# A change to a kernel

A Trainium2 kernel in raw Bass. Each change is traced through the code before it is run; then its result is given, and at the end why.

## The inputs

From the reference program:

~~~python
D_MODEL = 2048
BATCH = 1
SEQ = 256
DEPTH = 2
HEAD_DIM = 128
N_MIX_HEADS = D_MODEL // HEAD_DIM
N_ATTN_HEADS = 3 * N_MIX_HEADS // 4
N_SGU_GROUPS = N_MIX_HEADS - N_ATTN_HEADS
SGU_GROUP = HEAD_DIM
ATTN_WIDTH = N_ATTN_HEADS * HEAD_DIM
SGU_WIDTH = N_SGU_GROUPS * SGU_GROUP
MIX_IN = 3 * ATTN_WIDTH + 2 * SGU_WIDTH
CHUNK = 128
DILATED_BRANCHES = ((128, 1), (512, 4), (2048, 16))
BRANCH_BLOCK = 128
ROPE_THETA = 500000.0
ROPE_DIM = HEAD_DIM // 4
CONV_WIDTH = 3
D_FF = -(-8 * D_MODEL // (3 * 256)) * 256
N_EVEN = (DEPTH + 1) // 2
N_ODD = DEPTH // 2
EPS = 1e-6
kernel_name = "hybrid_dilated_attn_sgu_shortconv_adaln"
_drawn_inputs = setup_inputs
def setup_inputs(seed: int = 0) -> dict:
    key = jax.random.key(seed)
    ks = jax.random.split(key, 20)
    nrm = jax.random.normal
    f32 = jnp.float32
    d = D_MODEL
    x = nrm(ks[0], (BATCH, SEQ, d), f32)
    c = nrm(ks[1], (BATCH, d), f32)
    positions = (jnp.arange(SEQ, dtype=jnp.int32)[None, :]
                 + jax.random.randint(ks[2], (BATCH, 1), 0, 4096, dtype=jnp.int32))
    ada_w = nrm(ks[3], (DEPTH, d, 6 * d), f32) * (0.5 * d ** -0.5)
    ada_b = nrm(ks[4], (DEPTH, 6 * d), f32) * 0.02
    norm_mix = 1.0 + 0.02 * nrm(ks[5], (DEPTH, d), f32)
    norm_ffn = 1.0 + 0.02 * nrm(ks[6], (DEPTH, d), f32)
    ab_w_in = nrm(ks[7], (N_EVEN, d, MIX_IN), f32) * d ** -0.5
    sgu_w = nrm(ks[8], (N_EVEN, N_SGU_GROUPS, CHUNK, CHUNK), f32) * CHUNK ** -0.5
    sgu_b = 1.0 + 0.1 * nrm(ks[9], (N_EVEN, N_SGU_GROUPS, CHUNK), f32)
    ab_w_out = nrm(ks[10], (N_EVEN, ATTN_WIDTH + SGU_WIDTH, d), f32) * (ATTN_WIDTH + SGU_WIDTH) ** -0.5
    conv_w_in = nrm(ks[11], (N_ODD, d, 3 * d), f32) * d ** -0.5
    conv_w = nrm(ks[12], (N_ODD, CONV_WIDTH, d), f32) * CONV_WIDTH ** -0.5
    conv_w_out = nrm(ks[13], (N_ODD, d, d), f32) * d ** -0.5
    ffn_w_gate = nrm(ks[14], (DEPTH, d, D_FF), f32) * d ** -0.5
    ffn_w_up = nrm(ks[15], (DEPTH, d, D_FF), f32) * d ** -0.5
    ffn_w_down = nrm(ks[16], (DEPTH, D_FF, d), f32) * D_FF ** -0.5
    final_norm = 1.0 + 0.02 * nrm(ks[17], (d,), f32)
    return {"x": x, "c": c, "positions": positions, "ada_w": ada_w, "ada_b": ada_b,
            "norm_mix": norm_mix, "norm_ffn": norm_ffn, "ab_w_in": ab_w_in,
            "sgu_w": sgu_w, "sgu_b": sgu_b, "ab_w_out": ab_w_out,
            "conv_w_in": conv_w_in, "conv_w": conv_w, "conv_w_out": conv_w_out,
            "ffn_w_gate": ffn_w_gate, "ffn_w_up": ffn_w_up, "ffn_w_down": ffn_w_down,
            "final_norm": final_norm}
def setup_inputs(seed=0):
    import zlib
    import numpy as np
    out = dict(_drawn_inputs(seed))
    spreads = {}
    factors = {'norm_mix': 4.439, 'norm_ffn': 6.395, 'sgu_b': 4.6, 'final_norm': 2.832}
    for name, (base, spread) in spreads.items():
        noise = np.random.default_rng([zlib.crc32(name.encode()), seed]).standard_normal(out[name].shape)
        drawn = base * np.exp(spread * noise) if base else spread * noise
        out[name] = __import__('jax').numpy.asarray(drawn.astype(out[name].dtype))
    for name, factor in factors.items():
        out[name] = (out[name] * factor).astype(out[name].dtype)
    return out
~~~

## The kernel

This version passes the check below. Parts that the changes do not touch are left out, as marked.

~~~python
from contextlib import ExitStack
import numpy as np
import concourse.bass as bass
from concourse import mybir
F32 = mybir.dt.float32
F32R = mybir.dt.float32r
I32 = mybir.dt.int32
ALU = mybir.AluOpType
ACT = mybir.ActivationFunctionType
AX_X = mybir.AxisListType.X
P = 128
D = 2048
S = 256
KT = D // P
# ... lines 15 to 17 left out
COLS = 512
SCALE = float(P) ** -0.5
EPS = 1e-6
ROPE_DIM = 32
HALF = ROPE_DIM // 2
# ... lines 23 to 25 left out
HALF_PI = float(np.pi / 2)
SIN_MAX = 3.1415925
TWO_PI_A = 6.28125
TWO_PI_B = round((2 * np.pi - TWO_PI_A) * 2**19) / 2**19
TWO_PI_C = 2 * np.pi - TWO_PI_A - TWO_PI_B
# ... lines 31 to 33 left out
ADA_SLOTS = 6
ADA_COLS = 1024
SH_M, SC_M, G_M, SH_F, SC_F, G_F = range(6)
U_IN, U_OUT, U_F0, U_CI, U_CO, U_F1, U_END = 0, 44, 60, 192, 240, 256, 388
PIECES = 2 * U_END
# ... lines 39 to 44 left out
IN_UNITS = [(v, c, k) for v, (c, ks) in enumerate(VISITS) for k in ks]
LAST = {c: v for v, (c, ks) in enumerate(VISITS)}
UNIT_OF = {v: max(u for u, x in enumerate(IN_UNITS) if x[0] == v) for v in range(len(VISITS))}
VISIT_AT = {u: v for v, u in UNIT_OF.items()}
BEFORE = {v: w for v, (c, ks) in enumerate(VISITS) for w in range(v) if VISITS[w][0] == c}
SEEDED = [v for v in BEFORE if len(VISITS[v][1]) == 1]
KEPT = {c: n for n, c in enumerate((0, 3, 1, 4, 2, 5, 9, 10))}
FIRST_OF = {k: min(u for u, x in enumerate(IN_UNITS) if x[2] == k) for k in range(4)}
# ... lines 53 to 64 left out
GROUP_END = [sum(GROUP_UNITS[:g + 1]) - 1 for g in range(len(GROUP_UNITS))]
OUT_UNITS = ([(n, k) for k in (0, 1, 3, 2) for n in range(2)]
             + [(n, k) for n in range(2, 4) for k in range(4)])
OUT_LAST = {n: u for u, (n, k) in enumerate(OUT_UNITS)}
GROUP_END[G_OUT:G_OUT + 4] = [U_OUT + OUT_LAST[n] for n in range(4)]
GROUP_END[G_CI], GROUP_END[G_F1] = U_CI + 6, U_F1 + 6
CLOSING = {2 * u + 1: g for g, u in enumerate(GROUP_END)}
# ... lines 72 to 79 left out
    if c < F_VISITED:
        return G_F0 + 6 * F_VISITED + 2 * c
    return G_F0 + 6 * F_VISITED + 2 * c + (4 if c >= 6 else 0)
def chunk_frames(f, half):
    at = [{}, {}, {}]
    for i, c in enumerate(half):
        first = 6 * F_VISITED + 2 * c
        gate = 6 if f and c == 0 else 8 * i + 3
        for d, n in zip(at, (first, first + 1, first + 3) if visited(f, c) else (gate, 8 * i + 7, 8 * i + 9)):
            d[n] = c
# ... lines 90 to 100 stand in the diff
    return ADA[j][1] in (G_M, G_F)
def halves(j):
    return 1 if j in QUARTER_OF else 2
def cols_done(layer, which, n):
    j = ADA.index((layer, which, n))
    return COLS_BEFORE[j, halves(j) - 1] + 1
# ... lines 107 to 113 stand in the diff
def ada_to(u):
    for (u0, a0), (u1, a1) in zip(ADA_PACE, ADA_PACE[1:]):
        if u <= u1:
            return a0 + (a1 - a0) * (max(u, u0) - u0) // (u1 - u0)
SCORE_UNIT = (32, 33, 34, 35, 36, 37, 39, 40, 41, 42, 43, 44)
U_SG = 45
SCORE_AT = {u: n for n, u in enumerate(SCORE_UNIT)}
QK_TURNS = ((30, 0, 0, 0), (31, 0, 1, 0), (32, 0, 0, 1), (33, 0, 1, 1), (34, 1, 0, 0), (35, 1, 1, 0),
            (36, 1, 0, 1), (37, 1, 1, 1), (38, 2, 0, 0), (39, 2, 1, 0), (40, 2, 0, 1), (41, 2, 1, 1))
QK_TURNS = tuple(sorted(QK_TURNS))
QK_AT = {u: [b for b, q in enumerate(QK_TURNS) if q[0] == u] for u in range(U_SG + 2)}
QK_INDEX = {q[1:]: b for b, q in enumerate(QK_TURNS)}
# ... lines 126 to 132 stand in the diff
ADA_AT = {u: [(j, n) for j, at in ADA_REDUCE.items() for n, v in enumerate(at) if v == u] for u in range(U_END)}
REDUCED = [(q, 0) for q in range(QUARTERS)] + [r for u in range(U_END) for r in ADA_AT[u]]
RED_INDEX = {r: n for n, r in enumerate(REDUCED)}
ROWS_BEFORE = {r: sum(is_row(j) for j, n in REDUCED[:i]) for i, r in enumerate(REDUCED)}
COLS_BEFORE = {r: i - ROWS_BEFORE[r] for i, r in enumerate(REDUCED)}
RES = ([(G_OUT + n, n, t, n == 3) for n in range(4) for t in range(2)]
       + [(gate_group(0, 5) + 2 + n, n, t, False) for n in range(4) for t in range(2)]
       + [(gate_group(0, 10) + 2 + n, n, t, n == 3) for n in range(4) for t in range(2)]
       + [(G_CO + n, n, t, n == 3) for n in range(4) for t in range(2)]
       + [(gate_group(1, 5) + 2 + n, n, t, False) for n in range(4) for t in range(2)]
       + [(gate_group(1, 10) + 2 + n, n, t, n == 3) for n in range(4) for t in range(2)])
RES_GATE = ((0, G_M), (0, G_F), (0, G_F), (1, G_M), (1, G_F), (1, G_F))
R_OUT, R_F0, R_CO, R_F1 = 0, 8, 24, 32
BY_VE = [sum(r[3] for r in RES[:i]) for i in range(len(RES) + 1)]
# ... lines 147 to 165 left out
def reduced_by(u):
    done = [is_row(j) for v in range(u + 1) for j, n in ADA_AT[v]]
    return sum(done), len(done) - sum(done)
def heads_by(u):
    return sum(v + 4 <= u for v in SCORE_UNIT)
def acc_bank(g, t):
    return 2 * (g % 2) + t
def mod_column(layer, which, n):
    return 6 * KT * layer + KT * which + n
def decoder_kernel(nc, x_in, c_col, pos, ada_w, ada_b, g_mix, g_ffn, w_in, sgu_w, sgu_b, w_out,
                   conv_in, conv_w, conv_out, ff_gate, ff_up, ff_down, g_fin, freq_in, ident_in,
                   mask_in, out):
    with ExitStack() as ctx:
        def sb(name, shape, dt=F32):
            return ctx.enter_context(nc.sbuf_tensor(name, shape, dt))
# ... lines 181 to 183 left out
        sb("arena", [P, ARENA * 256])
        base = nc.sbuf_base - ARENA * 1024
        def at(name, kb, shape, dt=F32):
            return nc.alloc_sbuf_tensor_at(name, [P, *shape], dt, offset=base + kb * 1024)
# ... lines 188 to 190 left out
        mixed = at("mixed", 0, [KT, 2 * S], F32R)
# ... lines 192 to 209 left out
        gfin = at("gfin", 12, [D])
        act = at("act", 20, [24, 2 * S], F32R)
        x = sb("x", [P, 2, D])
        h = sb("h", [P, KT, 2 * S], F32R)
        final = nc.alloc_sbuf_tensor_at("final", [P, 8, COLS], F32, offset=nc.sbuf_base - KT * 2 * S * 4)
        raw = sb("raw", [P, RAW, 2, COLS])
        wlo = nc.alloc_sbuf_tensor_at("wlo", [P, RAW, 2, COLS], F32R, offset=nc.sbuf_base - RAW * 2 * COLS * 4)
        whi = [sb(f"whi{s}", [P, 2, COLS], F32R) for s in range(HIGH)]
        ada = sb("ada", [P, ADA_SLOTS, ADA_COLS])
        acc = sb("acc", [P, 2, ADA_COLS])
        acc_low = nc.alloc_sbuf_tensor_at("acc_low", [P, 2, ADA_COLS], F32R, offset=nc.sbuf_base - 2 * ADA_COLS * 4)
        grow = sb("grow", [P, D])
        grow_high = nc.alloc_sbuf_tensor_at("grow_high", [P, D], F32R, offset=nc.sbuf_base - D * 4)
        tmp = sb("tmp", [P, 2, COLS])
        junk = sb("junk", [P, COLS], mybir.dt.bfloat16)
        warm = sb("warm", [P, 4])
        mod = sb("mod", [P, 12 * KT])
# ... lines 227 to 233 stand in the diff
        ones = nc.alloc_sbuf_tensor_at("ones", [P, P], F32, offset=nc.sbuf_base - P * 4)
        ident = sb("ident", [P, P])
        sgub = sb("sgub", [P, GROUPS])
        freq = sb("freq", [P, HALF])
# ... lines 238 to 244 stand in the diff
        ms, std, rstd = (sb(n, [P, 2]) for n in ("ms", "std", "rstd"))
        mx, nmx, den, rden = (sb(n, [P, HEADS, 2]) for n in ("mx", "nmx", "den", "rden"))
        ps = ctx.enter_context(nc.psum_tensor("ps", [P, 8, COLS], F32))
        Q_BANK, S_BANK, P_BANK, O_BANK, ADA_BANK = 4, 5, 6, 7, 7
        raw_loaded = sems(" ".join(f"raw_loaded{s}" for s in range(RAW)))
        ada_loaded = sems(" ".join(f"ada_loaded{s}" for s in range(ADA_SLOTS)))
        x_loaded, const_loaded, c_loaded, gfin_loaded, out_stored = sems(
            "x_loaded const_loaded c_loaded gfin_loaded out_stored")
        hi_ready, lo_ready, piece_used = sems("hi_ready lo_ready piece_used")
        acc_done = sems("acc_done0 acc_done1")
        acc_free = sems("acc_free0 acc_free1 acc_free2 acc_free3")
        ada_step, ada_init, red_done, mod_done, row_done = sems("ada_step ada_init red_done mod_done row_done")
        pool_const, tril_ready, cact_ready, ang_step, trig_ready = sems(
            "pool_const tril_ready cact_ready ang_step trig_ready")
# ... lines 259 to 268 left out
        gelu_ready, mix_done, gated_ready, sg_turned, sg_hi, sg_ready = sems(
            "gelu_ready mix_done gated_ready sg_turned sg_hi sg_ready")
        y_turned, tap0, tap1, conv_ready = sems("y_turned tap0 tap1 conv_ready")
        gb_turned, cv_ready, cv_hi, cv_done = sems("gb_turned cv_ready cv_hi cv_done")
        act_turned, act_hi, act_ready = sems("act_turned act_hi act_ready")
        gained, out_ready, out_act = sems("gained out_ready out_act")
        N_CONST = 10
        def consumed(engine, v):
            if v in CLOSING:
                engine.wait_ge(acc_done[1], CLOSING[v] + 1)
# ... lines 279 to 286 stand in the diff
                if blocks == 4:
                    engine.wait_ge(hf_ready, BY_SA[k, i])
            else:
                engine.wait_ge(hf_ready, BY_SA[k, i] - 4 + blocks)
        def hf_of(k, i, m0, m1):
            return hfs[k][:, i % 3, P * m0:P * m1].rearrange("p (m t) -> p m t", m=m1 - m0)
        def h_of(k, i, m0, m1, low):
            t, q = TURNS[k][i]
            return h[:, 4 * q + m0:4 * q + m1, S * low + P * t:S * low + P * t + P]
# ... lines 296 to 305 stand in the diff
        def kept_of(c, t):
            return kept[:, KEPT[c], t, :] if c in KEPT else vtok[:, t, COLS * (c - 6):COLS * (c - 5)]
        def fkept_of(c, w):
            return fkept[:, 2 * (2 - c) + w] if c < 3 else fkept3[:, w]
        def whole(engine, c):
            for t in range(2):
                freed(engine, LAST[c], t)
        def freed(engine, g, t):
            engine.wait_ge(acc_free[acc_bank(g, t)], g // 2 + 1)
        def piece_of(v, k, n):
# ... lines 316 to 348 left out
                for k in range(8):
                    yield piece_of(conv_out, k, n)
            yield from feed_pieces(1)
        block = ctx.enter_context(nc.Block())
        @block.sync
        def _(sp):
            where = weight_pieces()
            def load_piece(v):
                if v >= RAW:
# ... lines 358 to 368 stand in the diff
            for a in range(ADA_SLOTS, KT):
                load_ada(a)
            for v in range(4):
                load_piece(v)
            for u in range(U_END):
                for v in (2 * u + 4, 2 * u + 5):
                    if v < PIECES:
                        load_piece(v)
                for a in range(ada_to(u - 1), ada_to(u)):
                    load_ada(a)
                if u == U_F1 + 8:
                    sp.wait_ge(h_ready, 32)
                    sp.dma_start(gfin[:, :], g_fin).then_inc(gfin_loaded, 16)
            for t, n in [(0, n) for n in (3, 0, 1, 2)] + [(1, n) for n in (2, 0, 3, 1)]:
                if t and n < 2:
                    sp.wait_ge(out_act, n + 1)
                else:
                    sp.wait_ge(out_ready, ((2, 3, 4, 1), (0, 0, 5, 6))[t][n])
                sp.dma_start(out[P * t:P * t + P, COLS * n:COLS * n + COLS], final[:, 4 * t + n, :]).then_inc(out_stored, 16)
            sp.wait_ge(out_stored, 8 * 16)
        @block.gpsimd
        def _(pool):
            def rope(i, kind):
# ... lines 392 to 398 left out
                nc.gpsimd.tensor_tensor(rb[:, :, :, 0:HALF], z[:, :, :, HALF:ROPE_DIM], sn[:, :, :, 0:HALF], ALU.mult)\
                    .then_inc(rope_step, 1)
                nc.gpsimd.tensor_tensor(rb[:, :, :, HALF:ROPE_DIM], z[:, :, :, 0:HALF], sn[:, :, :, HALF:ROPE_DIM],
                                        ALU.mult).then_inc(rope_step, 1)
                pool.wait_ge(rope_step, 3 * n + 3)
                nc.gpsimd.tensor_tensor(zz, ra[:, :, :, :], rb[:, :, :, :], ALU.add).then_inc(rope_ready, 1)
                pool.wait_ge(rope_ready, n + 1)
            def residual(r):
# ... lines 407 to 409 left out
                nc.gpsimd.tensor_tensor(xs, xs, tmp[:, r % 2, :], ALU.add).then_inc(x_pool, 1)
# ... lines 411 to 416 left out
            for u in range(U_F0):
# ... lines 418 to 421 left out
                for r, (g, n, t, on_ve) in enumerate(RES[:8]):
# ... lines 423 to 428 left out
        def _(sa):
# ... lines 430 to 434 left out
            def hi_next(u, half):
                if half:
                    row_high_part(u)
                if 2 * (u + 2) + half < PIECES:
                    hi_piece(2 * (u + 2) + half)
            def row_high_part(u):
                for j, n in ADA_AT.get(u + 1, ()):
                    if is_row(j):
                        gate = GATES.index(ADA[j][:2])
# ... lines 444 to 450 stand in the diff
                for j, n in ADA_AT[u]:
                    if is_row(j):
                        sa.wait_ge(red_done, RED_INDEX[j, n] + 1)
                        nc.scalar.activation(grow[:, row_columns(j, n)], ps[:, ADA_BANK, :], ACT.Copy).then_inc(row_done, 1)
            def evict(dst, g, t, func=ACT.Copy):
                sa.wait_ge(acc_done[t], g + 1)
                nc.scalar.activation(dst, ps[:, acc_bank(g, t), :], func).then_inc(acc_free[acc_bank(g, t)], 1)
            def seed(src, g, t, before):
                freed(sa, before, t)
                freed(sa, g - 2, t)
                nc.scalar.activation(ps[:, acc_bank(g, t), :], src, ACT.Copy).then_inc(seeded, 1)
# ... lines 462 to 473 left out
            def norm_std(k, t):
                sa.wait_ge(ms_ready, 2 * k + t + 1)
                nc.scalar.activation(std[:, t:t + 1], ms[:, t:t + 1], ACT.Sqrt, bias=eps[:, 0:1], scale=1.0 / D)\
# ... lines 477 to 484 left out
            def norm_scaled(k, i, layer, sh, blocks=range(4)):
# ... lines 486 to 488 left out
                sa.wait_ge(mod_done, norm_mod(k, layer, sh, q))
                if 8 * k + i >= 3:
                    sa.wait_ge(h_ready, 8 * k + i - 2)
                for m in blocks:
                    f = 4 * q + m
                    col = mod_column(layer, sh, f)
                    nc.scalar.activation(hfs[k][:, i % 3, P * m:P * m + P], ps[:, turn_bank(k, i, m), P * m:P * m + P], ACT.Identity,
                                         bias=mod[:, col:col + 1], scale=gsc[:, f:f + 1]).then_inc(hf_ready, 1)
# ... lines 497 to 511 left out
            def head_hi(n):
                m = SCORE_AT.get(n - 4)
                if m is not None:
                    sa.wait_ge(o_done, m + 1)
                    nc.scalar.activation(mixed[:, m, 0:S], ps[:, O_BANK, 0:S], ACT.Copy).then_inc(o_hi, 1)
            def norm_quarter(q):
                for i in (2 * q, 2 * q + 1):
                    if q:
                        norm_scaled(0, i, 0, SH_M)
                        norm_hi(0, i)
                    else:
                        norm_front(0, i, 0, SH_M)
# ... lines 524 to 558 left out
            def norm_first(u):
# ... lines 560 to 566 left out
                norm_back(1, 0, 0, SH_F)
# ... lines 568 to 572 left out
                norm_back(1, 1, 0, SH_F)
                for i in range(3, 5):
                    norm_xn(1, i)
            def feed(f, u0):
                u = u0
                for half in HALVES:
                    nd, nu = len(half), 8 * len(half)
                    silu_at, prod_at, turn_at = chunk_frames(f, half)
                    for n in range(nu + 4 * nd):
                        if u0 + (2 if f else 0) <= u + n < u0 + FEED_UNITS - 2:
                            hi_next(u + n, 0)
                            if n in silu_at:
                                c = silu_at[n]
                                for t in range(2):
                                    if c:
                                        freed(sa, gate_group(f, c - 1) + 1, t)
                                    evict(silu[:, t, :], gate_group(f, c), t, ACT.Silu)
# ... lines 590 to 598 left out
                            if f and u + n == u0 + 3:
                                norm_later(3, 1, SH_F, 3)
                            if u + n in F_TURNS:
                                q = F_TURNS[u + n]
                                for i in (2 * q, 2 * q + 1):
                                    norm_scaled(1, i, 0, SH_F)
# ... lines 605 to 609 left out
                                for t in range(2):
                                    sa.wait_ge(act_turned, 2 * (CHUNKS * f + c) + t + 1)
                                    k = 4 * (c - half[0])
                                    nc.scalar.activation(act[:, k:k + 4, P * t:P * t + P],
                                                         ps[:, 4 + t, :].rearrange("p (m t) -> p m t", m=4), ACT.Copy)\
                                        .then_inc(act_hi, 1)
                            keep_row(u + n)
                            if half[0] and n > nu + nd and (n - nu) % nd == 1:
                                r = (R_F0, R_F1)[f] + 8 + 2 * ((n - nu) // nd - 1)
                                square(r)
# ... lines 620 to 626 stand in the diff
                             (gain[:, 2:4, :], g_ffn), (cwt[:, :, :], conv_w), (ident[:, :], ident_in),
                             (mask[:, :], mask_in), (wst[:, :, :], sgu_w), (sgub[:, :], sgu_b)):
                sa.dma_start(dst, src).then_inc(const_loaded, 16)
            sa.wait_ge(pool_const, 2)
            sa.wait_ge(x_loaded, 16)
            for n in range(4):
                for t in range(2):
                    square_of(2 * n + t, n, t)
            norm_std(0, 0)
            norm_std(0, 1)
# ... lines 637 to 643 left out
            for n in range(U_SG + 2):
                v = VISIT_AT.get(n)
                hi_next(n, 0)
                for t in range(2):
                    if v is not None:
# ... lines 649 to 651 left out
                if n == TRIG_AT:
                    sa.wait_ge(ang_step, 12)
                    for dst, src, sign in ((cosf[:, :, 0:HALF], angc, 1.0), (cosf[:, :, HALF:ROPE_DIM], angc, 1.0),
                                           (sinf[:, :, 0:HALF], ang, -1.0), (sinf[:, :, HALF:ROPE_DIM], ang, 1.0)):
                        nc.scalar.activation(dst, src[:, :, :], ACT.Sin, scale=sign).then_inc(trig_ready, 1)
# ... lines 657 to 662 left out
                if m is not None:
                    sa.wait_ge(rden_done, m + 1)
                    for q, (a, b) in enumerate(((0, P), (P, 3 * P))):
                        nc.scalar.activation(prob[:, m % 2, a:b], prob[:, m % 2, a:b], ACT.Identity,
                                             scale=rden[:, m, q:q + 1]).then_inc(p_ready, 1)
                for b in QK_AT[n]:
                    _, i, kind, p = QK_TURNS[b]
# ... lines 670 to 675 left out
                if m is not None:
# ... lines 677 to 682 left out
                if m is not None:
                    sa.wait_ge(nmx_ready, m + 1)
                    for q, (a, b) in enumerate(((0, P), (P, 3 * P))):
# ... lines 686 to 704 left out
            norm_first(U_F0)
            feed(0, U_F0)
            norm(2, 1, SH_M, U_CI)
            for n in range(2, 51):
                u, g = U_CI + n, G_CI + n // 4
# ... lines 710 to 722 left out
                if n == 3:
                    norm_later(2, 1, SH_M, 3)
# ... lines 725 to 747 left out
            norm(3, 1, SH_F, U_F1)
            feed(1, U_F1)
# ... lines 750 to 758 left out
        def _(ve):
            def lo_piece(v):
                ve.wait_ge(hi_ready, v + 1)
                nc.vector.tensor_tensor(wlo[:, v % RAW], raw[:, v % RAW], whi[v % HIGH][:, :, :].bitcast(F32),
                                        ALU.subtract).then_inc(lo_ready, 1)
            def lo_next(u, half):
                if half:
                    row_low_part(u)
                if 2 * (u + 2) + half < PIECES:
                    lo_piece(2 * (u + 2) + half)
# ... lines 769 to 775 stand in the diff
                    col = mod_column(layer, which, 8 * n)
                    nc.vector.tensor_tensor(to.rearrange("p (m q) -> p m q", m=8),
                                            ident[:, :].unsqueeze(1).to_broadcast([P, 8, P]),
                                            adab[:, col:col + 8].unsqueeze(2).to_broadcast([P, 8, P]), ALU.mult)\
                        .then_inc(ada_init, 1)
                    ve.wait_ge(ada_init, sum(is_row(i) for i in range(j)) + 1)
                ve.wait_ge(ada_loaded[a % ADA_SLOTS], 16 * (a // ADA_SLOTS + 1))
                if k == 0 and not is_row(j):
# ... lines 784 to 790 stand in the diff
                for a in range(ada_to(u - 1), ada_to(u)):
                    ada_op(a)
            def row_low_part(u):
                for j, n in ADA_AT.get(u + 1, ()):
                    if is_row(j):
                        ve.wait_ge(row_hi, ROWS_BEFORE[j, n] + 1)
                        nc.vector.tensor_tensor(acc_low[:, j % 2, COLS * n:COLS * n + COLS],
                                                acc[:, j % 2, COLS * n:COLS * n + COLS], grow_high[:, row_columns(j, n)].bitcast(F32),
                                                ALU.subtract).then_inc(row_lo, 1)
            def keep_cols(j):
                ve.wait_ge(red_done, RED_INDEX[j, 0] + 1)
                of = ps[:, ADA_BANK, COLS - 8:COLS].rearrange("p (w f) -> p w f", w=2)
# ... lines 803 to 812 stand in the diff
                for j, n in ADA_AT[u]:
                    if j in QUARTER_OF:
                        keep_cols(j)
                        quarter_gain(j)
                    elif not is_row(j):
                        keep_turned(j, n)
            def quarter_gain(j):
                k, q = QUARTER_OF[j]
                col = mod_column(0, ADA[j][1] + 1, 4 * q)
                ve.wait_ge(mod_done, cols_done(*ADA[j]))
                nc.vector.scalar_tensor_tensor(out=gsc[:, 4 * q:4 * q + 4], in0=mod[:, col:col + 4], scalar=1.0,
# ... lines 824 to 830 stand in the diff
                    .then_inc(gsc_ready, 1)
            def mean(k, t):
                ve.wait_ge(sq_done, 8 * k + 6 + t + 1)
                nc.vector.tensor_reduce(ms[:, t:t + 1], ss[:, t, :], AX_X, ALU.add).then_inc(ms_ready, 1)
            def inverse(k, t):
                ve.wait_ge(std_ready, 2 * k + t + 1)
                nc.vector.reciprocal(rstd[:, t:t + 1], std[:, t:t + 1]).then_inc(rstd_ready, 1)
            def low_part(k, i, m0, m1):
                nc.vector.tensor_tensor(h_of(k, i, m0, m1, 1), hf_of(k, i, m0, m1), h_of(k, i, m0, m1, 0).bitcast(F32),
                                        ALU.subtract).then_inc(front_ready if m1 == 2 else h_ready, 1)
# ... lines 841 to 846 left out
            def norm_scaled(k, i, layer, sh, blocks):
# ... lines 848 to 850 left out
                ve.wait_ge(mod_done, norm_mod(k, layer, sh, q))
                for m in blocks:
                    f = 4 * q + m
                    col = mod_column(layer, sh, f)
                    nc.vector.tensor_scalar(hfs[k][:, i % 3, P * m:P * m + P],
                                            ps[:, turn_bank(k, i, m), P * m:P * m + P],
                                            gsc[:, f:f + 1], mod[:, col:col + 1], ALU.mult, ALU.add).then_inc(hf_ve, 1)
# ... lines 858 to 893 left out
            def residual(r):
                g, n, t, on_ve = RES[r]
                layer, which = RES_GATE[r // 8]
                ve.wait_ge(acc_done[t], g + 1)
                ve.wait_ge(row_done, rows_done(layer, which, n // 2))
# ... lines 899 to 904 left out
                if on_ve:
# ... lines 906 to 908 left out
                    nc.vector.tensor_tensor(xs, xs, tmp[:, r % 2, :], ALU.add).then_inc(x_ve, 1)
            def norm_first(u):
# ... lines 911 to 915 left out
                norm_front(1, 0, 0, SH_F)
# ... lines 917 to 921 left out
                norm_front(1, 1, 0, SH_F)
# ... lines 923 to 965 left out
            def head_lo(n):
                m = SCORE_AT.get(n - 4)
                if m is not None:
# ... lines 969 to 971 left out
            def add_visit(v):
                for t in range(2):
# ... lines 974 to 976 left out
                    nc.vector.tensor_tensor(of, ps[:, acc_bank(v, t), :], of, ALU.add).then_inc(acc_free[acc_bank(v, t)], 1)
# ... lines 978 to 980 left out
            def angles():
# ... lines 982 to 984 left out
                angle(4, nc.vector.tensor_scalar(turns[:, :, :], ang[:, :, :], 1.0 / (2 * np.pi), ROUND, ALU.mult, ALU.add))
                angle(5, nc.vector.tensor_scalar(turns[:, :, :], turns[:, :, :], -ROUND, None, ALU.add))
                for n, part in enumerate((TWO_PI_A, TWO_PI_B, TWO_PI_C)):
                    angle(6 + n, nc.vector.scalar_tensor_tensor(out=ang[:, :, :], in0=turns[:, :, :], scalar=-part,
                                                                in1=ang[:, :, :], op0=ALU.mult, op1=ALU.add))
                angle(9, nc.vector.tensor_scalar(angc[:, :, :], ang[:, :, :], HALF_PI, -2 * np.pi, ALU.is_gt, ALU.mult))
                angle(10, nc.vector.scalar_tensor_tensor(out=angc[:, :, :], in0=angc[:, :, :], scalar=HALF_PI,
                                                         in1=ang[:, :, :], op0=ALU.add, op1=ALU.add))
                angle(11, nc.vector.tensor_scalar(ang[:, :, :], ang[:, :, :], SIN_MAX, -SIN_MAX, ALU.min, ALU.max))
                angle(12, nc.vector.tensor_scalar(angc[:, :, :], angc[:, :, :], SIN_MAX, -SIN_MAX, ALU.min, ALU.max))
            ve.wait_ge(cact_ready, 1)
            for a in range(KT):
# ... lines 997 to 1006 left out
            norm_front(0, 0, 0, SH_M)
            lo_piece(1)
            norm_front(0, 1, 0, SH_M)
            lo_piece(2)
            lo_piece(3)
            for n in range(U_SG + 2):
                m = SCORE_AT.get(n - 1)
                if m is not None:
# ... lines 1015 to 1017 left out
                if m is not None:
# ... lines 1019 to 1021 left out
                    nc.vector.scalar_tensor_tensor(out=prob[:, m % 2, :], in0=ps[:, S_BANK, 0:3 * P], scalar=SCALE,
                                                   in1=mask[:, :], op0=ALU.mult, op1=ALU.add).then_inc(sc_used, 1)
                    ve.wait_ge(sc_used, m + 1)
                    for q, (a, b) in enumerate(((0, P), (P, 3 * P))):
                        nc.vector.tensor_reduce(mx[:, m, q:q + 1], prob[:, m % 2, a:b], AX_X, ALU.max).then_inc(mx_done, 1)
# ... lines 1027 to 1038 left out
                if n == U_SG:
                    ve.wait_ge(gelu_ready, 2)
                    for t in range(2):
                        ve.wait_ge(mix_done, t + 1)
                        for g in range(GROUPS):
                            cols = slice(P * g, P * g + P)
                            nc.vector.scalar_tensor_tensor(out=gated[:, t, cols], in0=ps[:, S_BANK - t, cols],
                                                           scalar=sgub[:, g:g + 1], in1=kept[:, KEPT[SG_U], t, cols],
                                                           op0=ALU.add, op1=ALU.mult).then_inc(gated_ready, 1)
# ... lines 1048 to 1069 left out
            norm_first(U_F0)
            feed(0, U_F0)
            norm(2, 1, SH_M, 1, U_CI)
            for n in range(2, 51):
                u, g = U_CI + n, G_CI + n // 4
# ... lines 1075 to 1087 left out
                if i < 4 and step in (9, 10):
                    b = 2 * i + step - 9
                    for d in (1, 2):
                        for m in range(2):
# ... lines 1092 to 1096 left out
                            nc.vector.scalar_tensor_tensor(
                                out=taps[:, k % 4, d:S], in0=ps[:, 4 + b % 2, S * m:S * m + S - d],
                                scalar=cwt[:, 2 - d, k:k + 1], in1=taps[:, k % 4, d:S], op0=ALU.mult, op1=ALU.add)\
# ... lines 1100 to 1124 left out
            norm(3, 1, SH_F, 3, U_F1)
            feed(1, U_F1)
# ... lines 1127 to 1133 left out
            def store(t, n):
                to, r = final[:, 4 * t + n, :], rstd[:, t:t + 1]
                if n < 3:
                    ve.wait_ge(gained, 3 * t + n + 1)
                    nc.vector.tensor_scalar(to, to, r, None, ALU.mult).then_inc(out_ready, 1)
                else:
                    nc.vector.scalar_tensor_tensor(out=to, in0=x[:, t, COLS * n:COLS * n + COLS], scalar=r,
# ... lines 1141 to 1155 left out
        def _(pe):
            def half_unit(u, g, t, first, last, of, k0, half):
                v = 2 * u + half
                on = g in SEEDED
                to = ps[:, acc_bank(g, t), :]
                if t == 0:
                    pe.wait_ge(lo_ready, v + 1)
                for k in range(2):
# ... lines 1164 to 1167 left out
                    nc.tensor.matmul(to, high, whi[v % HIGH][:, k, :], start=begin, stop=False, skip_group_check=on)
                    nc.tensor.matmul(to, high, wlo[:, v % RAW, k, :], start=False, stop=False, skip_group_check=on)
                    ins = nc.tensor.matmul(to, low, whi[v % HIGH][:, k, :], start=False, stop=end, skip_group_check=on)
# ... lines 1171 to 1174 left out
            def begin(g, t):
                if g in SEEDED:
                    pe.wait_ge(seeded, 2 * SEEDED.index(g) + t + 1)
                elif g >= 2:
                    freed(pe, g - 2, t)
            def unit(u, g, n, nu, of, ready=None, value=None, k0=None):
                by_tokens = ((0, 0), (1, 0), (0, 1), (1, 1))
                by_pieces = ((0, 0), (0, 1), (1, 0), (1, 1))
                for half, t in by_tokens if n == nu - 1 else by_pieces:
                        if n == 0 and half == 0:
                            begin(g, t)
                        if ready is front_ready:
                            pe.wait_ge((h_ready if half else front_ready), value(t))
                        elif ready is not None and half == 0:
                            pe.wait_ge(ready, value(t))
                        half_unit(u, g, t, n == 0 and g not in SEEDED, n == nu - 1, of, 4 * n if k0 is None else k0, half)
            def tokens_unit(u, g, t, n, nu, of, k0=None, between=None, front=None):
                if n == 0:
                    begin(g, t)
                for half in range(2):
                    if front is not None:
                        pe.wait_ge((front_ready, h_ready)[half], (2 * front + t, 8 * front + t)[half] + 1)
                    half_unit(u, g, t, n == 0, n == nu - 1, of, 4 * n if k0 is None else k0, half)
                    if half == 0 and between is not None:
                        norm_turn(*between)
            def last_units(u, g, nu, of, k=None):
                for t in range(2):
# ... lines 1202 to 1208 stand in the diff
                    pe.wait_ge(row_done, ROWS_BEFORE[j, n])
                return acc[:, j % 2, :]
            def reduce_cols(j):
                pe.wait_ge(ones_ready, 1)
                sums = ready_sums(j, 0)
                for n in range(8):
                    ins = nc.tensor.matmul(ps[:, ADA_BANK, COLS - 8 + n:COLS - 7 + n], sums[:, P * n:P * n + P],
                                           ones_r[:, 0:1].bitcast(F32), start=True, stop=True)
                ins.then_inc(red_done, 1)
            def turn_cols(j, n):
                sums = ready_sums(j, n)
                for m in range(4):
                    col = COLS * n + P * m
                    ins = turn(ps[:, ADA_BANK, P * m:P * m + P], sums[:, col:col + P])
                ins.then_inc(red_done, 1)
            def reduce_row(j, n):
# ... lines 1225 to 1227 left out
                nc.tensor.matmul(ps[:, ADA_BANK, :], ones_r[:, :], grow_high[:, row_columns(j, n)], start=True, stop=False)
                nc.tensor.matmul(ps[:, ADA_BANK, :], ones_r[:, :], acc_low[:, j % 2, COLS * n:COLS * n + COLS],
                                 start=False, stop=True).then_inc(red_done, 1)
            def idle_work(n):
                pe.wait_ge(ones_ready, 1)
                for _ in range(n):
# ... lines 1234 to 1245 left out
            def turn(to, src):
                return nc.tensor.transpose(to, src, ident[:, :])
            def norm_turn(k, i):
                pe.wait_ge(xn_ready, 8 * k + i + 1)
                if turned_before(k, i) is not None:
# ... lines 1251 to 1311 left out
            def out_unit(n):
# ... lines 1313 to 1318 left out
                unit(U_OUT + n, G_OUT + m, ks.index(k), 4, mixed, ready, lambda t: value, 4 * k)
            def heads_out(n):
                m = SCORE_AT.get(n - 4)
                if m is not None:
# ... lines 1323 to 1328 left out
                    pe.wait_ge(mod_done, QUARTERS + cols)
# ... lines 1330 to 1336 left out
            for k in range(7, 11):
                summed(pe, OPS.index((0, k)))
                idle_work(3)
            norm_turn(0, 0)
            for k in range(12, 15):
                summed(pe, OPS.index((0, k)))
# ... lines 1343 to 1346 left out
            for n in range(U_SG + 2):
                if n < 44:
                    v, c, k = IN_UNITS[n]
                    ks = VISITS[v][1]
                    unit(n, v, ks.index(k), len(ks), h, (h_ready if k else front_ready) if n == FIRST_OF[k] else None,
# ... lines 1352 to 1358 left out
                for b in QK_AT[n]:
                    _, i, kind, p = QK_TURNS[b]
# ... lines 1361 to 1365 left out
                    for m in range(2):
                        for t in range(2):
                            col = P * (2 * p + m)
                            ins = turn(ps[:, Q_BANK, S * m + P * t:S * m + P * t + P], kept[:, KEPT[(Q, K)[kind][i]], t, col:col + P])
                    ins.then_inc(qk_turned, 1)
                m = SCORE_AT.get(n)
                if m is not None:
# ... lines 1373 to 1380 left out
                if m is not None:
# ... lines 1382 to 1399 left out
                if n == U_SG + 1:
                    pe.wait_ge(gated_ready, 2 * GROUPS)
                    for p in range(2):
                        for m in range(2):
                            for t in range(2):
                                col = P * (2 * p + m)
                                ins = turn(ps[:, S_BANK - p, S * m + P * t:S * m + P * t + P], gated[:, t, col:col + P])
# ... lines 1407 to 1413 left out
            feed(0, U_F0)
            norm_units(2, U_CI, G_CI)
            for n in range(8, 50):
                u = U_CI + n
# ... lines 1418 to 1422 left out
                if i < 4 and step in (9, 10):
# ... lines 1424 to 1430 left out
                    for m in range(2):
                        for t in range(2):
                            col = P * (2 * p + m)
                            ins = turn(ps[:, 4 + p, S * m + P * t:S * m + P * t + P], yt[:, t, col:col + P])
                    ins.then_inc(y_turned, 1)
                if i and step == 1:
                    freed(pe, G_CI + 3 * i - 1, 0)
                    freed(pe, G_CI + 3 * i - 1, 1)
                    for p in range(2):
# ... lines 1440 to 1444 left out
                        for m in range(2):
                            for t in range(2):
                                col = P * (2 * p + m)
                                ins = turn(ps[:, 6 - 2 * p, S * m + P * t:S * m + P * t + P], gb[:, t, col:col + P])
# ... lines 1449 to 1457 left out
            norm_units(3, U_F1, G_F1)
            feed(1, U_F1)
def mask_constant():
    dist = np.arange(S)[:, None] - np.arange(S)[None, :]
    count = sum((dist >= 0) & (dist % d == 0) & (dist // d <= w // d) for w, d in BRANCHES)
    m = np.where(count > 0, np.log(np.maximum(count, 1)), MASKED).astype(np.float32)
    return np.concatenate([m[:P, :P], m[P:]], axis=1)
def rope_constant():
    freq = (np.float32(ROPE_THETA) ** (-np.arange(0, ROPE_DIM, 2, dtype=np.float32) / np.float32(ROPE_DIM)))
    return np.broadcast_to(freq.astype(np.float32), (P, HALF))
def kernel(**inputs):
    import concourse.bacc as bacc
    from concourse.bass_utils import run_bass_kernel_spmd
    a = {k: np.asarray(v) for k, v in inputs.items()}
    def columns(v):
        return np.moveaxis(v.reshape(*v.shape[:-1], -1, P), -1, 0)
    def pieces(w):
# ... lines 1475 to 1489 stand in the diff
        "w_in": pieces(a["ab_w_in"][0]),
        "sgu_w": np.transpose(a["sgu_w"][0], (2, 0, 1)),
        "sgu_b": a["sgu_b"][0].T,
        "w_out": pieces(a["ab_w_out"][0]),
        "conv_in": pieces(a["conv_w_in"][0]),
        "conv_w": columns(a["conv_w"][0]),
        "conv_out": pieces(a["conv_w_out"][0]),
        "ff_gate": pieces(a["ffn_w_gate"]),
        "ff_up": pieces(a["ffn_w_up"]),
        "ff_down": pieces(a["ffn_w_down"]),
        "g_fin": np.broadcast_to(a["final_norm"], (P, D)),
        "freq_in": rope_constant(),
        "ident_in": np.eye(P, dtype=np.float32),
        "mask_in": mask_constant(),
    }
    arrays = {k: np.ascontiguousarray(v) for k, v in arrays.items()}
# ... lines 1506 to 1508 left out
    out = nc.dram_tensor("out", (S, D), F32, kind="ExternalOutput").ap()
    decoder_kernel(nc, **aps, out=out)
    r = run_bass_kernel_spmd(nc, [arrays], core_ids=[0])
    return np.ascontiguousarray(r.results[0]["out"])[None]
~~~

## The check

Each version is built for the chip and then run in the instruction-level simulator with its race detector on. The run must end, and the outputs must be finite and agree with the reference within bounds. A version can fail by a data race, a semaphore race, a deadlock, NaN or inf, wrong values, a read of memory that it has not written, or a refusal by the build. The simulator fills memory that was never written with NaN and refuses most reads of bytes that still belong to an earlier tile.

## Change 1, to the kernel above

~~~diff
--- before.py
+++ after.py
@@ -90,11 +90,14 @@
     return at
 ADA = ([(0, SH_M, q) for q in range(4)] + [(0, G_M, n) for n in range(2)]
        + [(0, SH_F, q) for q in range(4)] + [(0, G_F, n) for n in range(2)]
-       + [(1, w, n) for w in (SC_M, SH_M, SC_F, G_M, SH_F, G_F) for n in range(2)])
+       + [(1, SH_M, None)] + [(1, G_M, n) for n in range(2)] + [(1, SH_F, None)] + [(1, G_F, n) for n in range(2)])
 QUARTERS = 4
 QUARTER_OF = {j: (k, q) for k, w in ((0, SH_M), (1, SH_F)) for q in range(4) for j in (ADA.index((0, w, q)),)}
 GATES = ((0, G_M), (0, G_F), (1, G_M), (1, G_F))
-OPS = [(j, k) for j in range(len(ADA)) for k in range(KT)]
+QUADS = [j for j, tile in enumerate(ADA) if tile[2] is None]
+STEPS = [4 * KT if j in QUADS else KT for j in range(len(ADA))]
+OPS = [(j, k) for j in range(len(ADA)) for k in range(STEPS[j])]
+LAST_OP = [sum(STEPS[:j + 1]) - 1 for j in range(len(ADA))]
 ANGLES_AT, TRIG_AT = 3, 5
 REDUCE_AT = {9: 1, 17: 2, 25: 3}
 def is_row(j):
@@ -107,7 +110,7 @@
 def rows_done(layer, which, n):
     return ROWS_BEFORE[ADA.index((layer, which, n)), 1] + 1
 def norm_mod(k, layer, which, q):
-    return cols_done(layer, which, q // 2 if k > 1 else q)
+    return cols_done(layer, which, None if k > 1 else q)
 def norm_gain(k, q):
     return 8 + 2 * (k - 2) + q // 2 + 1 if k > 1 else 4 * k + q + 1
 ADA_PACE = ((-1, KT), (8, 32), (16, 48), (24, 64), (33, 80), (42, 93), (50, 110), (U_F0 - 3, 123), (U_F0 + 1, 124), (U_F0 + 3, 128), (U_F0 + 19, 160), (U_F0 + 42, 192), (U_CI - 3, 284), (U_CI + 3, 286), (U_F1 - 3, 362), (U_F1 + 3, 364), (U_F1 + 24, 384), (U_END, 384))
@@ -126,7 +129,7 @@
 BOUNDARY = [u + d for u in (U_F0, U_CI, U_F1) for d in (-2, -1, 0, 1)]
 ADA_REDUCE = {}
 for j in range(QUARTERS, len(ADA)):
-    u = next(u for u in range(U_END) if ada_to(u) > OPS.index((j, KT - 1))) + 2
+    u = next(u for u in range(U_END) if ada_to(u) > LAST_OP[j]) + 2
     free = [v for v in range(u, U_END) if v - 4 not in SCORE_UNIT and v not in BOUNDARY and not (is_row(j) and v - 4 in BOUNDARY)]
     ADA_REDUCE[j] = tuple(free[:halves(j)])
 F_TURNS = {max(ADA_REDUCE[j][0], U_F0 + q + 1): q for j, (k, q) in QUARTER_OF.items() if k and q}
@@ -227,7 +230,8 @@
         adab = sb("adab", [P, 12 * KT])
         gain = sb("gain", [P, 4, KT])
         gsc = sb("gsc", [P, KT])
-        cact = sb("cact", [P, KT])
+        silu_c = sb("silu_c", [P, 5 * KT])
+        cact, quad_cact = silu_c[:, 0:KT], silu_c[:, KT:5 * KT]
         cwt = sb("cwt", [P, 3, KT])
         eps = sb("eps", [P, 2])
         ones_r = sb("ones_r", [P, P], F32R)
@@ -238,7 +242,7 @@
         posi = sb("posi", [P, 2], I32)
         posf = sb("posf", [P, 2])
         ang, turns, angc = (sb(n, [P, 2, HALF]) for n in ("ang", "turns", "angc"))
-        csum = nc.alloc_sbuf_tensor_at("csum", [P, 4], F32, offset=nc.sbuf_base - 2 * HALF * 4)
+        csum = nc.alloc_sbuf_tensor_at("csum", [P, 16], F32, offset=nc.sbuf_base - 2 * HALF * 4)
         cosf = sb("cosf", [P, 2, ROPE_DIM])
         sinf = sb("sinf", [P, 2, ROPE_DIM])
         ss = sb("ss", [P, 2, 4])
@@ -279,8 +283,7 @@
             else:
                 engine.wait_ge(piece_used, USED_TO[v + 1])
         def summed(engine, a):
-            j, k = OPS[a]
-            engine.wait_ge(ada_step, KT * j + k + 1)
+            engine.wait_ge(ada_step, a + 1)
         def scaled(engine, k, i, blocks=4):
             if (k, i) in SHARED:
                 engine.wait_ge(hf_ve, 2 * SHARED.index((k, i)) + 2)
@@ -296,10 +299,10 @@
         def columns_of(v, j):
             layer, which, n = ADA[j]
             return v[:, :].rearrange("p (w f) -> p w f", f=KT)[:, which:which + 2, 4 * n:4 * n + 4]
-        def half_columns(v, j, n):
-            layer, which, q = ADA[j]
-            col = mod_column(layer, which, 8 * q + 4 * n)
-            return v[:, col:col + 4]
+        def quad_columns(v, j, n):
+            layer, which, _ = ADA[j]
+            col = mod_column(layer, which, 0)
+            return v[:, col:col + 2 * KT].rearrange("p (q f) -> p q f", q=4)[:, :, 4 * n:4 * n + 4]
         def row_columns(j, n):
             first = ADA_COLS * ADA[j][2] + COLS * n
             return slice(first, first + COLS)
@@ -358,11 +361,10 @@
                     consumed(sp, v - RAW)
                 sp.dma_start(raw[:, v % RAW], next(where)).then_inc(raw_loaded[v % RAW], 16)
             def load_ada(a):
-                j, k = OPS[a]
                 if a >= ADA_SLOTS:
                     summed(sp, a - ADA_SLOTS)
-                sp.dma_start(ada[:, a % ADA_SLOTS], ada_w[j, k]).then_inc(ada_loaded[a % ADA_SLOTS], 16)
-            sp.dma_start(cact[:, :], c_col).then_inc(c_loaded, 16)
+                sp.dma_start(ada[:, a % ADA_SLOTS], ada_w[a]).then_inc(ada_loaded[a % ADA_SLOTS], 16)
+            sp.dma_start(silu_c[:, :], c_col).then_inc(c_loaded, 16)
             for a in range(ADA_SLOTS):
                 load_ada(a)
             sp.dma_start(x[:, :, :], x_in.rearrange("(t p) d -> p t d", p=P)).then_inc(x_loaded, 16)
@@ -444,7 +446,7 @@
                         if gate:
                             g = RES[(R_OUT, R_F0 + 8, R_CO)[gate - 1] + 7][0]
                             freed(sa, g, 1)
-                        summed(sa, OPS.index((j, KT - 1)))
+                        summed(sa, LAST_OP[j])
                         nc.scalar.activation(grow_high[:, row_columns(j, n)], acc[:, j % 2, COLS * n:COLS * n + COLS],
                                              ACT.Copy).then_inc(row_hi, 1)
             def keep_row(u):
@@ -620,7 +622,7 @@
                                 square(r + 1)
                     u += nu + 4 * nd
             sa.wait_ge(c_loaded, 16)
-            nc.scalar.activation(cact[:, :], cact[:, :], ACT.Silu).then_inc(cact_ready, 1)
+            nc.scalar.activation(silu_c[:, :], silu_c[:, :], ACT.Silu).then_inc(cact_ready, 1)
             sa.wait_ge(pool_const, 1)
             nc.scalar.activation(ones_r[:, :], ones[:, :], ACT.Copy).then_inc(ones_ready, 1)
             for dst, src in ((freq[:, :], freq_in), (posi[:, :], pos), (adab[:, :], ada_b), (gain[:, 0:2, :], g_mix),
@@ -769,7 +771,8 @@
             def ada_op(a):
                 j, k = OPS[a]
                 layer, which, n = ADA[j]
-                to, src, c = acc[:, j % 2, :], ada[:, a % ADA_SLOTS, :], cact[:, k:k + 1]
+                to, src = acc[:, j % 2, :], ada[:, a % ADA_SLOTS, :]
+                c = quad_cact[:, k:k + 1] if j in QUADS else cact[:, k:k + 1]
                 if k == 0 and j >= 2:
                     ve.wait_ge(red_done, RED_INDEX[j - 2, halves(j - 2) - 1] + 1)
                 if k == 0 and is_row(j):
@@ -784,7 +787,7 @@
                     nc.vector.tensor_scalar(to, src, c, None, ALU.mult).then_inc(ada_step, 1)
                 else:
                     if k:
-                        ve.wait_ge(ada_step, KT * j + k)
+                        ve.wait_ge(ada_step, a)
                     nc.vector.scalar_tensor_tensor(out=to, in0=src, scalar=c, in1=to, op0=ALU.mult, op1=ALU.add)\
                         .then_inc(ada_step, 1)
             def ada_ops(u):
@@ -803,10 +806,11 @@
                 nc.vector.tensor_tensor(columns_of(mod, j), of, columns_of(adab, j), ALU.add).then_inc(mod_done, 1)
             def keep_turned(j, n):
                 ve.wait_ge(red_done, RED_INDEX[j, n] + 1)
-                nc.vector.tensor_reduce(csum[:, :], ps[:, ADA_BANK, :].rearrange("p (m q) -> p m q", m=4), AX_X, ALU.add)\
+                nc.vector.tensor_reduce(csum[:, :], ps[:, ADA_BANK, :].rearrange("p (m r) -> p m r", m=16), AX_X, ALU.add)\
                     .then_inc(cols_summed, 1)
                 ve.wait_ge(cols_summed, COLS_BEFORE[j, n] - len(QUARTER_OF) + 1)
-                nc.vector.tensor_tensor(half_columns(mod, j, n), csum[:, :], half_columns(adab, j, n), ALU.add)\
+                nc.vector.tensor_tensor(quad_columns(mod, j, n), csum[:, :].rearrange("p (m q) -> p q m", m=4),
+                                        quad_columns(adab, j, n), ALU.add)\
                     .then_inc(mod_done, 1)
                 ve.wait_ge(mod_done, COLS_BEFORE[j, n] + 1)
             def keep_mod(u):
@@ -824,7 +828,7 @@
                                                in1=gain[:, 2 * k, 4 * q:4 * q + 4], op0=ALU.add, op1=ALU.mult)\
                     .then_inc(gsc_ready, 1)
             def scale_gain(layer, sc, n, of):
-                ve.wait_ge(mod_done, cols_done(layer, sc, n))
+                ve.wait_ge(mod_done, cols_done(layer, sc - 1, None))
                 col = mod_column(layer, sc, 8 * n)
                 nc.vector.scalar_tensor_tensor(out=gsc[:, 8 * n:8 * n + 8], in0=mod[:, col:col + 8], scalar=1.0,
                                                in1=gain[:, of, 8 * n:8 * n + 8], op0=ALU.add, op1=ALU.mult)\
@@ -1202,7 +1206,7 @@
                     for d in range(2):
                         tokens_unit(u + d, g, t, nu - 2 + d, nu, of, None, (k, 0) if k and t and d else None)
             def ready_sums(j, n):
-                summed(pe, OPS.index((j, KT - 1)))
+                summed(pe, LAST_OP[j])
                 if COLS_BEFORE[j, n]:
                     pe.wait_ge(mod_done, COLS_BEFORE[j, n])
                 if ROWS_BEFORE[j, n]:
@@ -1475,15 +1479,19 @@
         w = w.reshape(*w.shape[:-2], -1, 2, P, w.shape[-1] // COLS, COLS)
         return np.swapaxes(w, -4, -2)
     def modulation(layer, which, n):
-        w = a["ada_w"][layer].reshape(KT, P, 6, D)
+        w = a["ada_w"][layer]
+        if n is None:
+            w = w[:, D * which:D * which + 2 * D].reshape(4 * KT, P // 4, 4, ADA_COLS)
+            return np.swapaxes(w, 1, 2).reshape(4 * KT, P, ADA_COLS)
+        w = w.reshape(KT, P, 6, D)
         if (layer, which) in ((0, SH_M), (0, SH_F)):
             return w[:, :, which:which + 2, COLS * n:COLS * n + COLS].reshape(KT, P, ADA_COLS)
         return w[:, :, which, ADA_COLS * n:ADA_COLS * n + ADA_COLS]
     arrays = {
         "x_in": a["x"][0],
-        "c_col": columns(a["c"][0]),
+        "c_col": np.concatenate([columns(a["c"][0]), np.tile(a["c"][0].reshape(4 * KT, P // 4).T, (4, 1))], axis=1),
         "pos": a["positions"][0].reshape(2, P).T,
-        "ada_w": np.stack([modulation(*tile) for tile in ADA]),
+        "ada_w": np.concatenate([modulation(*tile) for tile in ADA]),
         "ada_b": columns(a["ada_b"]).reshape(P, -1),
         "g_mix": columns(a["norm_mix"]),
         "g_ffn": columns(a["norm_ffn"]),
~~~

### Trace

1. Hunks in the diff's order.
- `ADA` shrinks from 24 tiles to 18. Layer 1's shift and scale become one tile per norm with `n` None. `QUADS`, `STEPS` and `LAST_OP` are new, and `OPS` has uneven tiles.
- `norm_mod` asks `cols_done` for the None tile.
- `ADA_REDUCE` schedules from `LAST_OP[j]`.
- `cact` becomes a slice of `silu_c` [P, 80], with `quad_cact` beside it. `csum` grows to 16 columns over `angc`.
- `summed` waits for `a + 1` on `ada_step`.
- `quad_columns` replaces `half_columns`.
- `load_ada` reads `ada_w[a]`, and the c DMA and the Silu cover 80 columns.
- `row_high_part` and `ready_sums` wait on `LAST_OP[j]`.
- `ada_op` picks its scalar from `quad_cact` for quads and waits on `a`.
- `keep_turned` reduces 16 groups of 32. `scale_gain` waits on the merged tile.
- The host repacks `c_col` and `ada_w`.

2. Op counts. Tiles 0-3 hold ops 0-63, 4-5 hold 64-95, 6-9 hold 96-159 and 10-11 hold 160-191. Tile 12 (quad SH_M) holds 192-255, tiles 13 and 14 (layer 1 G_M) hold 256-287, tile 15 (quad SH_F) holds 288-351, and tiles 16-17 hold 352-383. The total is 384, equal to the last value of `ADA_PACE`. `ada_step` rises by one per op in order, so `a + 1` in `summed` and `a` in `ada_op` equal the old values.

3. Is the quad packing consistent? The host reshapes 2048 rows by 4096 columns to (64, 32, 4, 1024) and swaps. Partition 32q+r of step k then holds row 32k+r, columns 1024q and up. `np.tile(a["c"][0].reshape(4 * KT, P // 4).T, (4, 1))` gives c[32k+r] at partition 32q+r, column k, which matches. For other tiles `modulation` gives (16, 128, 1024), and the concatenation is (384, 128, 1024). Consistent.

4. Do the reduced columns land right? `turn_cols` transposes four 128-blocks, so the free index in block m is 32q+r. The reduce with `m=16` gives `csum[p, 4m+q]`, feature 1024q+512n+128m+p. `quad_columns` addresses column 8q+4n+m of the 32 starting at shift, which is feature 128(8q+4n+m)+p, the same. Both operands are [P, 4, 4]. The 32 columns cover shift and scale, since SC follows SH at 0/1 and 3/4. Values are right.

5. `csum` storage: 64 bytes from the start of `angc`, whose size is 2*16*4 = 128 bytes. It fits. `angc` is last used by the Sin at unit 5, and the first `keep_turned` is for tile 12, far later. VectorE reads only one PSUM tensor here, and the output is fp32 in SBUF. The operands are legal.

6. `cact`: the single DMA writes all of `silu_c`, `sa.wait_ge(c_loaded, 16)` precedes the Silu, and `ve.wait_ge(cact_ready, 1)` precedes every `ada_op`. Both slices are written before the first read. The growth is 64 floats, 256 bytes per partition, which is small.

7. Column waits: `halves(12)` is 2, so `cols_done(1, SH_M, None)` names the second half of tile 12. The scale columns are then complete as well. `scale_gain` passes `sc - 1`, that is 0 or 3, and both exist with None. Those indices resolve.

8. When are the reductions now placed? For tile 12, `LAST_OP` is 255. Between (102, 192) and (189, 284), `ada_to(u)` is 192 + 92(u-102)//87. At u = 163 it is 192 + 5612//87 = 256, the first value above 255. Units 165 and 166 reduce it.

9. Tile 13, layer 1 G_M, n = 0: `LAST_OP` is 271. 92(u-102)//87 must reach 80. At u-102 = 75 it is 6900//87 = 79, and at 76 it is 6992//87 = 80. So u = 178 and the search starts at 180. `BOUNDARY` is 58-61, 190-193 and 254-257, and neither 180 nor 176 is in it. 176 is not in `SCORE_UNIT`. So `ADA_REDUCE[13]` is (180, 181), inside the first feed block (60-191).

10. In the old order, layer 1 G_M was tiles 18 and 19. Tile 18 ended at op 303, reached after (195, 286), when 76(u-195)//58 is at least 18. That is u = 209 and a reduction at 211, after U_CI = 192. The move therefore carries a gate row reduction from conv time into feed 0.

11. Does `grow` tolerate that? `grow` is one [P, D] buffer shared by all gates, still holding layer 0 G_F for the second half's residuals. `row_high_part` protects it: `g = RES[(R_OUT, R_F0 + 8, R_CO)[gate - 1] + 7][0]`, then `freed(sa, g, 1)`. `GATES.index((1, G_M))` is 2, so the entry is R_F0 + 8 = 16, and RES[23] is `gate_group(0, 10) + 2 + 3` with t = 1. That is the last down group of feed 0. No overwrite race occurs, but ScalarE must wait for that group.

12. Can the group finish while ScalarE waits? `row_high_part(u)` looks at `ADA_AT.get(u + 1)`, so the wait sits at unit 179, half 1, in `hi_next`. In that function it stands before `hi_piece(2 * (u + 2) + half)`, which is `hi_piece(363)`. The feed loop calls `hi_next` for its units up to `u0 + FEED_UNITS - 2`, and unit 179 lies within that range. The half 1 call is in left-out lines, but piece 363 is odd and must come through it.

13. Follow the chain. ScalarE waits for `acc_free` of bank `acc_bank(g, 1)` to reach g//2+1, released only when group g's result has been consumed. That residual waits on `ve.wait_ge(acc_done[t], g + 1)`. Group g is the last of the four down groups, closing feed 0 at unit 191. TensorE must run units 181 to 191 first. `half_unit` has `pe.wait_ge(lo_ready, v + 1)`, and v = 363 needs `lo_piece(363)`, which waits on `hi_ready` of 364. That increment belongs to `hi_piece(363)`, behind the blocked wait on the same in-order ScalarE stream.

14. Could another release meet the count? Each group adds one to its bank and a given bank serves every second group, so g//2+1 needs g itself. Earlier groups cannot supply it. The cycle ScalarE, VectorE, TensorE, ScalarE closes on every schedule.

15. Remaining places: op 272 (tile 14, k = 0) waits on tile 12's second reduction at 166, which is earlier. Tile 14 ends at op 287, first passed at u = 197, reduced from 199, after the boundary. Only tile 13's two reductions fall before the conv block.

16. The layout, indices, counts and storage hold. The fault is the schedule: layer 1's G_M row is prepared at unit 179, while its guard waits for the residual of unit 191. Nothing found is met earlier. The forecast is a deadlock.

Verdict before the run: it deadlocks (chance of passing: 4 in 100).

### Result

The version deadlocked.

~~~text
DeadlockException: Deadlock detected!
simulate(): machine quiescent with 55 timeline(s) still parked — deadlock:
  core 0 I-1365: parked on SemWait { wait: SyncWait { sync_type: semaphore, id: 121, ant_name: Some("piece_used"), wait_mode: sem_ge_imm, wait_value: Some(270), wait_reg: None }, receive_overhead_ns: 0 }
  core 0 I-16049: parked on SemWait { wait: SyncWait { sync_type: semaphore, id: 140, ant_name: Some("row_lo"), wait_mode: sem_ge_imm, wait_value: Some(9), wait_reg: None }, receive_overhead_ns: 29 }
~~~

## Trying a fix

Steps 9 to 14 found it. `row_lo` 9 is the first row after layer 0's eight, tile 13's first half, reduced at unit 180; its high part waits for unit 191's group. `piece_used` 270 is likely a starved load. G_M must be reduced after feed 0.

~~~diff
--- before.py
+++ after.py
@@ -91,5 +91,5 @@
 ADA = ([(0, SH_M, q) for q in range(4)] + [(0, G_M, n) for n in range(2)]
        + [(0, SH_F, q) for q in range(4)] + [(0, G_F, n) for n in range(2)]
-       + [(1, SH_M, None)] + [(1, G_M, n) for n in range(2)] + [(1, SH_F, None)] + [(1, G_F, n) for n in range(2)])
+       + [(1, SH_M, None), (1, SH_F, None)] + [(1, w, n) for w in (G_M, G_F) for n in range(2)])
 QUARTERS = 4
 QUARTER_OF = {j: (k, q) for k, w in ((0, SH_M), (1, SH_F)) for q in range(4) for j in (ADA.index((0, w, q)),)}
@@ -114,5 +114,5 @@
 def norm_gain(k, q):
     return 8 + 2 * (k - 2) + q // 2 + 1 if k > 1 else 4 * k + q + 1
-ADA_PACE = ((-1, KT), (8, 32), (16, 48), (24, 64), (33, 80), (42, 93), (50, 110), (U_F0 - 3, 123), (U_F0 + 1, 124), (U_F0 + 3, 128), (U_F0 + 19, 160), (U_F0 + 42, 192), (U_CI - 3, 284), (U_CI + 3, 286), (U_F1 - 3, 362), (U_F1 + 3, 364), (U_F1 + 24, 384), (U_END, 384))
+ADA_PACE = ((-1, KT), (8, 32), (16, 48), (24, 64), (33, 80), (42, 93), (50, 110), (U_F0 - 3, 123), (U_F0 + 1, 124), (U_F0 + 3, 128), (U_F0 + 19, 160), (U_F0 + 42, 192), (U_CI - 3, 284), (U_CI + 3, 286), (U_CI + 40, 352), (U_F1 - 3, 362), (U_F1 + 3, 364), (U_F1 + 24, 384), (U_END, 384))
 def ada_to(u):
     for (u0, a0), (u1, a1) in zip(ADA_PACE, ADA_PACE[1:]):
~~~

Quad SH_F becomes tile 13, reduced at 217 and 218. G_M becomes tiles 14 and 15; the new pace point reduces them at 226, 227, 234 and 235, after feed 0 and before unit 240. Accumulator reuse still follows: op 336 falls at 224, op 352 at 235. G_F keeps its slots. The risks are left-out loops that may skip a row in those units, and a fault hidden behind the deadlock. Chance of passing: 84 in 100.

The patched version passed the check.

The pass confirms that reducing layer 1's `G_M` after feed 0 lets the run end with values in bounds; the patched version was not run on a chip. The patch cures the fault and keeps the merged tiles, giving up only their place in `ADA`: `SH_F` now precedes `G_M`. The pace hunk was not tested alone: without it, tile 15 would be reduced at 248 and 249. The reading of `piece_used` was a guess.

## Why change 1 failed

The rule comes from the guard in `row_high_part`: a row may be prepared only where the group it waits for can finish without anything queued behind that wait. Before the change, `SC_M`, `SH_M` and `SC_F` stood ahead of layer 1's `G_M` in `ADA`, which kept its rows in conv time. A chip would hang too: the Trainium skill's page on debugging hangs names unsatisfiable semaphore waits as a cause.

The trace in hindsight. Steps 9 to 13 decided it, and their numbers recount the same. One slip is the last sentence of step 15: tile 12's reductions (step 8) also fall before the conv block, so its "only" holds just for layer 1's gate rows. Nothing in the forecast rests on it.

Step 13 takes a longer route to the cycle, through `lo_ready` and piece 363. The row reduction of unit 180 already needs the missing `row_lo`, a nearer link that the trace did not name.

Steps 12 and 13 leaned on left-out lines for the half-1 `hi_next` call and the release by the residual; the deadlock supports both. The value checks of steps 3 and 4 were not tested by that run, but the patched version keeps those lines and its values are in bounds.

To carry over. When tiles in a schedule table are reordered, resized or paced anew and a shared buffer is guarded by a wait on an earlier user's last group, recompute the unit of each guarded write. Check that this group can finish without anything queued behind the wait.
